# A change to a kernel

A Trainium2 kernel in raw Bass. Each change is traced through the code before it is run; then its result is given, and at the end why.

## The inputs

From the reference program:

~~~python
D_MODEL = 1024
BATCH = 1
SEQ = 512
DEPTH = 2
DEC_BATCH = 8
DEC_SEQ = 8
PAST_LEN = 1024
PAGE_SIZE = 128
POOL_WINDOWS = (2, 4, 8, 16)
POOL_GROUPS = 4
POOL_GROUP_DIM = D_MODEL // 8
D_POOL = POOL_GROUPS * POOL_GROUP_DIM
POOL_BUF = max(POOL_WINDOWS) - 1
HG_HEADS = 4
HG_DK = D_MODEL // 8
HG_DV = D_MODEL // 8
D_HGK = HG_HEADS * HG_DK
D_HG = HG_HEADS * HG_DV
HG_CHUNK = 64
MLA_HEADS = 8
MLA_NOPE = D_MODEL // 16
MLA_ROPE = D_MODEL // 32
MLA_V = D_MODEL // 16
Q_RANK = D_MODEL // 4
KV_RANK = D_MODEL // 8
D_MLA = MLA_HEADS * MLA_V
MLA_SCALE = (MLA_NOPE + MLA_ROPE) ** -0.5
ROPE_THETA = 10000.0
ATTN_BLOCK = 128
D_FF = 2816
CONV_W = 3
D_IN = D_POOL + 2 * D_HGK + 2 * D_HG + Q_RANK + KV_RANK + MLA_ROPE + 3 * D_MODEL
DN_ALPHA = (2 * DEPTH) ** 0.25
DN_BETA = (8 * DEPTH) ** -0.25
LN_EPS = 1e-5
RMS_EPS = 1e-6
kernel_name = 'hybrid_pool_hgrn2_mla_convffn_step'
~~~

The reference program's inputs, by name, type and shape:

~~~text
x_prompt: float32 [1, 512, 1024]
x_sample: float32 [8, 8, 1024]
cache_ckv: float32 [2, 80, 128, 128]
cache_kpe: float32 [2, 80, 128, 32]
state_pool: float32 [2, 8, 15, 512]
state_hgrn: float32 [2, 8, 4, 128, 128]
state_conv: float32 [2, 8, 2, 5632]
page_table: int32 [8, 8]
w_in: float32 [2, 1024, 6048]
pool_w: float32 [2, 4, 128, 128]
pool_scale: float32 [2, 512]
hg_lower_bounds: float32 [2, 512]
hg_norm: float32 [2, 512]
q_norm: float32 [2, 256]
w_uq: float32 [2, 256, 768]
kv_norm: float32 [2, 128]
w_uk: float32 [2, 128, 8, 64]
w_uv: float32 [2, 128, 8, 64]
w_br_pool: float32 [2, 512, 1024]
w_br_hg: float32 [2, 512, 1024]
w_br_mla: float32 [2, 512, 1024]
w_out: float32 [2, 1024, 1024]
ln1_g: float32 [2, 1024]
ln1_b: float32 [2, 1024]
ffn_w_up: float32 [2, 1024, 5632]
ffn_conv_w: float32 [2, 3, 5632]
ffn_conv_b: float32 [2, 5632]
ffn_w_down: float32 [2, 2816, 1024]
ln2_g: float32 [2, 1024]
ln2_b: float32 [2, 1024]
~~~

## The kernel

This version passes the check below. Parts that the changes do not touch are left out, as marked.

~~~python
from contextlib import ExitStack
import concourse.bass as bass
import numpy as np
from concourse import mybir
F32 = mybir.dt.float32
I32 = mybir.dt.int32
ALU = mybir.AluOpType
ACT = mybir.ActivationFunctionType
AX_X = mybir.AxisListType.X
P = 128
D_MODEL = 1024
SEQ = 512
DEPTH = 2
DEC_BATCH = 8
DEC_SEQ = 8
PAST_LEN = 1024
PAGE = 128
N_PAGES = PAST_LEN // PAGE
SAMPLES = DEC_BATCH * DEC_SEQ
T = SEQ + SAMPLES
HALF = T // 2
KD = D_MODEL // P
POOL_GROUPS = 4
POOL_BUF = 15
HEADS = 4
MLA_HEADS = 8
NOPE = 64
ROPE = 32
MLA_V = 64
Q_RANK = 256
KV_RANK = 128
MLA_SCALE = (NOPE + ROPE) ** -0.5
D_FF = 2816
KF = D_FF // P
D_POOL = 512
DN_ALPHA = (2 * DEPTH) ** 0.25
LN_EPS = 1e-5
RMS_EPS = 1e-6
CHUNK = 128
N_PAGE_BUFS = 4
N_CHUNK = SEQ // CHUNK
LEVELS = (1, 2, 4, 8, 16, 32, 64)
SMALL_LEVELS = 3
# ... lines 44 to 56 left out
V_PSCALE, V_LB, V_HGN, V_QN, V_KVN = 0, 4, 12, 16, 18
V_LN1G, V_LN1B, V_LN2G, V_LN2B = 19, 27, 35, 43
V_CW, V_CB = 51, 51 + 3 * 2 * KF
N_VEC = V_CB + 2 * KF
S_UQ, S_POOLW = 0, 2 * 768
S_UK, S_UV = S_POOLW + 512, S_POOLW + 1024
S_VEC = S_POOLW + 1536
N_SMALL = S_VEC + N_VEC
C_MASK = 0
# ... lines 66 to 74 left out
EXT_P = POOL_BUF + SEQ
EXT = EXT_P + DEC_BATCH * (POOL_BUF + DEC_SEQ)
CX_P = 2 + SEQ
CX = CX_P + DEC_BATCH * (2 + DEC_SEQ)
# ... lines 79 to 82 left out
TILE_HGATE = TILE_U + 4
TILE_YPOOL = TILE_HGATE + 4
TILE_SSQ_HG = TILE_YPOOL + 4
TILE_MERGE = TILE_SSQ_HG + 4
TILE_OUT = TILE_MERGE + 6 * KD
TILE_LN1 = TILE_OUT + KD
TILE_UP = TILE_LN1 + 2
TILE_DOWN = TILE_UP + 2 * KF
TILE_LN2 = TILE_DOWN + KD
N_TILES = TILE_LN2 + 2
# ... lines 93 to 100 stand in the diff
    who += [dve] * KD + [dve] * 2
    assert len(who) == N_TILES
# ... lines 103 to 116 left out
ACT_TILES = CONSUMER.count("act")
DVE_TILES = CONSUMER.count("dve")
ROOT_CKV, ROOT_CQ, ROOT_HG, ROOT_LN1, ROOT_LN2, N_ROOTS = 0, 1, 2, 6, 7, 8
N_ATT = MLA_HEADS * N_CHUNK
N_HG = HEADS * (N_CHUNK + 1)
class Signal:
    def __init__(self, sem, per_layer):
# ... lines 124 to 130 stand in the diff
            return ctx.enter_context(nc.sbuf_tensor(name, [parts, cols], dt))
        def sem(name):
            return ctx.enter_context(nc.semaphore(name))
# ... lines 134 to 140 left out
        lq = sb("lq", KD * T)
        logf = lq[:, 0:4 * T].rearrange("p (h t) -> p h t", h=4)
        q_hg = lq[:, 4 * T:8 * T].rearrange("p (h t) -> p h t", h=4)
        rT = lq[:, :].rearrange("p (k t) -> p k t", k=KD)
        kbuf = sb("kbuf", 4 * T)
        k_hg = kbuf[:, :].rearrange("p (h t) -> p h t", h=4)
        ln_sum, ln_sq_sum = kbuf[:, 0:T], kbuf[:, T:2 * T]
        ln_sq = [kbuf[:, 2 * T:3 * T], kbuf[:, 3 * T:4 * T]]
# ... lines 149 to 159 left out
        scores_hg = mreg[:, 4 * T + 256:4 * T + 512].rearrange("p (b k) -> p b k", b=2)
        v_blocks = mreg[0:SAMPLES, 4 * T + 512:4 * T + 1536].rearrange("p (b v) -> p b v", b=DEC_BATCH)
        ckv = sb("ckv", T)
        kpe = sb("kpe", T)
        r1 = sb("r1", KF * T)
# ... lines 165 to 194 left out
        BIG = 4 * SEQ
        lev_sz = BIG + SMALL_LEVELS * T
        level_big = [r1[:, i * lev_sz:i * lev_sz + BIG].rearrange("p (l t) -> p l t", l=4) for i in range(2)]
        level_small = [r1[:, i * lev_sz + BIG:(i + 1) * lev_sz].rearrange("p (l t) -> p l t", l=SMALL_LEVELS)
                       for i in range(2)]
# ... lines 200 to 206 stand in the diff
        gate_sig = [r1[:, i * T:(i + 1) * T] for i in range(2)]
# ... lines 208 to 218 stand in the diff
        pool_hist = r2[:, o:o + 480].rearrange("p (g b c) -> p g b c", g=4, b=DEC_BATCH)
# ... lines 220 to 222 left out
        conv_h = [[r2[:, (4 + 2 * b + x) * CX:(5 + 2 * b + x) * CX] for x in range(2)] for b in range(2)]
# ... lines 224 to 229 stand in the diff
        lb_log = sb("lb_log", 4)
        lb_log1m = sb("lb_log1m", 4)
        end_decay = sb("end_decay", HEADS * 12)[:, :].rearrange("p (h n) -> p h n", h=HEADS)
        stat = sb("stat", 20)
        mask8 = const[:, C_MASK:C_MASK + 1024].rearrange("p (l t) -> p l t", l=8)
# ... lines 235 to 241 left out
        vec = small[:, S_VEC:S_VEC + N_VEC]
        w_uq = small[:, S_UQ:S_UQ + 1536].rearrange("p (k n) -> p k n", k=2)
        w_pool = small[:, S_POOLW:S_POOLW + 512].rearrange("p (g n) -> p g n", g=4)
        w_ukT = small[:, S_UK:S_UK + 512].rearrange("p (j c) -> p j c", j=4)
        w_uv = small[:, S_UV:S_UV + 512].rearrange("p (h v) -> p h v", h=8)
        ps = ctx.enter_context(nc.psum_tensor("ps", [P, 8 * 512], F32))
        bank = [ps[:, i * 512:(i + 1) * 512] for i in range(8)]
# ... lines 249 to 257 left out
        def halves(tile):
            return slot(tile).rearrange("p (a n) -> p a n", a=2)[:, :, 0:HALF]
        def two(ap):
            return ap.rearrange("p (a n) -> p a n", a=2)
        def signal(name, per_layer):
            return Signal(sem(name), per_layer)
# ... lines 264 to 266 left out
        ones_ready = sem("ones_ready")
# ... lines 268 to 275 left out
        small_ready = signal("small_ready", 16)
# ... lines 277 to 283 stand in the diff
        tile_ready = signal("tile_ready", N_TILES)
        tile_act = signal("tile_act", ACT_TILES)
        tile_dve = signal("tile_dve", DVE_TILES)
        lb_log_ready = signal("lb_log_ready", 1)
        lb_in_ready = signal("lb_in_ready", 1)
        prep_dve = signal("prep_dve", 8)
# ... lines 290 to 296 stand in the diff
# ... lines 297 to 331 left out
# ... lines 332 to 337 stand in the diff
        hg_masked = signal("hg_masked", N_HG)
        hg_scores = signal("hg_scores", N_HG)
        hg_turned = signal("hg_turned", N_HG)
        hg_k_rows = signal("hg_k_rows", N_HG)
        hg_o = signal("hg_o", 2 * HEADS)
        hg_o_taken = signal("hg_o_taken", 2 * HEADS)
        hg_upd = signal("hg_upd", HEADS * (N_CHUNK + 2))
        hg_state = signal("hg_state", HEADS * (N_CHUNK + 2))
        hg_sq = signal("hg_sq", HEADS)
        hg_chain = signal("hg_chain", HEADS)
        hg_out = signal("hg_out", HEADS)
        sig_ready = signal("sig_ready", 3 * KD)
# ... lines 350 to 359 stand in the diff
# ... lines 360 to 366 left out
# ... lines 367 to 372 stand in the diff
            sp.dma_start(lb_all[:, :], small_in[0, :, S_VEC + V_LB:S_VEC + V_LB + 8]).then_inc(lb_loaded, 16)
            sp.dma_start(table[:, :], page_table).then_inc(table_ready, 16)
# ... lines 375 to 392 left out
            def load_pages(l, b):
                for j in range(N_PAGES):
                    n = sp.value_load(table[0:1, b * N_PAGES + j:b * N_PAGES + j + 1], min_val=0,
                                      max_val=pages_in.shape[1] - 1)
                    if j == 0 and b >= N_PAGE_BUFS:
                        sp.wait_ge(*smp_pv.at(l, b - N_PAGE_BUFS + 1))
                    elif j == 0 and b >= 2:
# ... lines 400 to 408 stand in the diff
# ... lines 409 to 474 left out
        def _(pe):
# ... lines 476 to 480 left out
            def product(tile, pairs, split=HALF):
                out = slot(tile)
                mm = None
                for a, (lo, hi) in enumerate(((0, split), (split, T))):
                    for k, (w, x) in enumerate(pairs):
                        mm = pe.matmul(out[0:w.shape[-1], a * 512:a * 512 + hi - lo], w, x[:, lo:hi],
                                       start=(k == 0), stop=(k == len(pairs) - 1))
                return mm
# ... lines 489 to 538 left out
            def smp_score(l, b):
# ... lines 540 to 542 left out
                else:
# ... lines 544 to 557 stand in the diff
                pe.matmul(out, ql, ckv[:, t0:t0 + DEC_SEQ], start=True, stop=False)
                pe.matmul(out, qp, kpe[0:ROPE, t0:t0 + DEC_SEQ], start=False, stop=True
# ... lines 560 to 581 left out
            def smp_turn_back(l, b):
# ... lines 583 to 586 left out
                pe.transpose(bank[3][:, 0:P], s_out_rows_all, ident).then_inc(smp_cols.sem, 1)
            def hg_pair_scores(l, n):
# ... lines 589 to 594 stand in the diff
                    pe.wait_ge(*hg_k_rows.at(l, n))
                out = ps[:, 1024 * (n % 2):1024 * (n % 2) + 1024]
# ... lines 597 to 608 left out
            def hg_sums(l, n):
                h, c = divmod(n, N_CHUNK + 1)
                pe.wait_ge(*hg_scores.at(l, n + 1))
                ups = h * (N_CHUNK + 2) + c
                if c < N_CHUNK:
                    t0, t1 = c * P, (c + 1) * P
                    if c == 0 and h >= 1:
                        pe.wait_ge(*hg_o_taken.at(l, 2 * h - 1))
                    mm = pe.matmul(bank[4][:, t0:t1], v_hg[:, c, h * P:(h + 1) * P], scores_hg[:, n % 2, :],
                                   start=True, stop=(c == 0))
                    if ups:
                        pe.wait_ge(*hg_state.at(l, ups))
                    if c:
                        mm = pe.matmul(bank[4][:, t0:t1], state_p[:, h, :], decayed[:, h % 2, 0, t0:t1],
                                       start=False, stop=True)
                    if c == N_CHUNK - 1:
                        mm.then_inc(hg_o.sem, 1)
                    pe.wait_ge(*hg_k_rows.at(l, n + 1))
                    pe.matmul(bank[7][:, 0:P], k_rows[:, n % 2, :], v_hg[:, c, h * P:(h + 1) * P],
                              start=True, stop=True).then_inc(hg_upd.sem, 1)
                    return
                if h >= 1:
                    pe.wait_ge(*hg_o_taken.at(l, 2 * h))
                else:
                    pe.wait_ge(*state_s_ready.at(l, 16))
                pe.matmul(bank[5][:, 0:SAMPLES], v_hg[0:SAMPLES, 4, h * P:(h + 1) * P],
                          scores_hg[0:SAMPLES, n % 2, 0:SAMPLES], start=True, stop=False)
                for b in range(DEC_BATCH):
                    t0 = SEQ + b * DEC_SEQ
                    mm = pe.matmul(bank[5][:, b * DEC_SEQ:(b + 1) * DEC_SEQ], state_s[:, b, h, :],
                                   decayed[:, h % 2, 0, t0:t0 + DEC_SEQ], start=False, stop=(b == DEC_BATCH - 1))
                mm.then_inc(hg_o.sem, 1)
                pe.wait_ge(*hg_k_rows.at(l, n + 1))
                pe.wait_ge(*blocks_ready.at(l, h + 1))
                for part in range(2):
                    pe.wait_ge(*hg_state.at(l, ups + part))
                    pe.matmul(bank[7][:, :], k_rows[0:SAMPLES, n % 2, :], v_blocks[:, 4 * part:4 * part + 4, :],
                              start=True, stop=True).then_inc(hg_upd.sem, 1)
# ... lines 647 to 672 left out
            with pe.Fori(0, DEPTH) as l:
# ... lines 674 to 783 left out
# ... lines 784 to 797 stand in the diff
                pe.wait_ge(*hg_state.at(l, HEADS * (N_CHUNK + 2)))
                for h in range(HEADS):
# ... lines 800 to 839 left out
                pe.wait_ge(*taken_at(l, TILE_LN2 + 1))
                pe.sem_inc(layer_done.sem, 1)
# ... lines 842 to 847 stand in the diff
            act.activation(lb_tmp[:, 8:16], lb_tmp[:, 0:8], ACT.Exp).then_inc(lb_exp, 1)
# ... lines 849 to 859 left out
            def att_take(l, n):
# ... lines 861 to 864 left out
# ... lines 865 to 873 stand in the diff
                if j >= 2:
# ... lines 875 to 884 stand in the diff
# ... lines 885 to 895 left out
                act.activation(lb_log1m[:, :], lb_tmp[:, 4:8], ACT.Ln).then_inc(lb_log_ready.sem, 1)
                for j in range(4):
# ... lines 898 to 905 stand in the diff
                act.activation(prep[0], prep[0], ACT.Ln, bias=1.0).then_inc(prep_act.sem, 1)
# ... lines 907 to 949 left out
                for b in range(DEC_BATCH + 2):
# ... lines 951 to 964 left out
                    if 1 <= b <= DEC_BATCH:
                        act.wait_ge(*smp_pv.at(l, b))
# ... lines 967 to 972 stand in the diff
                    act.activation(decayed[:, h % 2, 1, :], decayed[:, h % 2, 1, :], ACT.Exp).then_inc(lev_exp.sem, 1)
                    act.activation(end_decay[:, h, 0:4],
# ... lines 975 to 991 left out
                for n in range(N_HG):
# ... lines 993 to 1000 left out
                    if c == 0 and h >= 1:
                        act.wait_ge(*hg_o_taken.at(l, 2 * h))
                        act.activation(logf[:, h - 1, :], q_hg[:, h - 1, :], ACT.Square).then_inc(hg_sq.sem, 1)
# ... lines 1004 to 1010 stand in the diff
# ... lines 1011 to 1045 left out
                act.wait_ge(*layer_done.at(l, 10))
# ... lines 1047 to 1052 stand in the diff
            dve.memset(ones[:, :], 1.0).then_inc(ones_ready, 1)
# ... lines 1054 to 1068 left out
            dve.tensor_tensor(lb_all[:, 4:8], lb_tmp[:, 12:16], lb_tmp[:, 4:8], ALU.mult).then_inc(lb_ready, 1)
# ... lines 1070 to 1077 stand in the diff
                ins = dve.stream_shuffle(rope_tmp, src, swap)
                return ins, count + 1
# ... lines 1080 to 1098 left out
            def att_normalise(l, n):
                keys = (n % N_CHUNK + 1) * P
                dve.wait_ge(*att_exp.at(l, n + 1))
                if n >= 3:
                    dve.wait_ge(*att_probs.at(l, n - 2))
                dve.reciprocal(att_stat(n, 3), att_stat(n, 2)).then_inc(att_recip.sem, 1)
                dve.wait_ge(*att_recip.at(l, n + 1))
                dve.tensor_scalar(probs[:, n % 3, 0:keys], probs[:, n % 3, 0:keys], att_stat(n, 3), None,
                                  ALU.mult).then_inc(att_probs.sem, 1)
# ... lines 1108 to 1110 left out
            def residual(l, which, j):
                tile = (TILE_OUT, TILE_DOWN)[which] + j
                dve.wait_ge(*tile_ready.at(l, tile + 1))
                dve.scalar_tensor_tensor(out=two(rT[:, j, :]), in0=two(xT[:, j, :]), scalar=DN_ALPHA,
# ... lines 1115 to 1142 stand in the diff
# ... lines 1143 to 1146 left out
                dve.tensor_scalar(lb_tmp[:, 4:8], lb_tmp[:, 8:12], -1.0, 1.0, ALU.mult, ALU.add
                                  ).then_inc(chain_dve.sem, 1)
# ... lines 1149 to 1169 stand in the diff
                                             in1=rs_c, op0=ALU.mult, op1=ALU.mult).then_inc(cq_normed.sem, 1)
                dve.wait_ge(*taken_at(l, TILE_KPE))
# ... lines 1172 to 1220 left out
                for h in range(MLA_HEADS):
                    g = ROPE * (h % 4)
                    ins = dve.tensor_copy(qpe_s[:, :, h, :],
                                          qpe[g:g + ROPE, h // 4, SEQ:T].rearrange("p (b t) -> p b t", b=DEC_BATCH))
                ins.then_inc(qpe_s_ready.sem, 1)
                dve.wait_ge(const_ready, 16)
# ... lines 1227 to 1235 stand in the diff
                def smp_stats(b):
# ... lines 1237 to 1276 left out
                for g in range(POOL_GROUPS):
# ... lines 1278 to 1281 left out
                    for a in range(g + 1):
                        first = 2 * lag - 1
                        dve.tensor_tensor(win[a % 2][:, first:EXT], src[:, first:EXT], src[:, first - lag:EXT - lag],
                                          ALU.add).then_inc(pool_win.sem, 1)
# ... lines 1286 to 1294 stand in the diff
                    dve.wait_ge(*pool_fix.at(l, 2 * g + 1))
# ... lines 1296 to 1307 left out
                for g in range(POOL_GROUPS):
                    dve.wait_ge(*tile_ready.at(l, TILE_YPOOL + g + 1))
                    dve.wait_ge(*pool_fix.at(l, 2 * g + 2))
                    dve.wait_ge(*pool_d_ready.at(l, g + 1))
# ... lines 1312 to 1372 stand in the diff
                    dve.wait_ge(*hg_o_taken.at(l, 2 * h + 2))
# ... lines 1374 to 1438 left out
        def _(pool):
# ... lines 1440 to 1461 stand in the diff
                    ins = pool.tensor_tensor(to_end[:, lo:hi].rearrange("p (n b) -> p n b", b=w),
                                             src[:, :, w - 1:w].broadcast_to([P, (hi - lo) // w, w]), src,
                                             ALU.subtract)
# ... lines 1465 to 1476 stand in the diff
# ... lines 1477 to 1498 left out
            with pool.Fori(0, DEPTH) as l:
# ... lines 1500 to 1512 left out
                for m in range(3 * KD):
# ... lines 1514 to 1517 left out
                    pool.wait_ge(*taken_at(l, TILE_MERGE + 2 * m + 1))
# ... lines 1519 to 1531 stand in the diff
                for u in range(2):
                    for x in range(2):
                        ins = pool.memset(conv_x[u][x][:, 0:2], 0.0)
                ins.then_inc(conv_zero.sem, 1)
                with pool.Fori(0, KF // 2) as i:
# ... lines 1537 to 1546 left out
                    for u in range(2):
                        for x in range(2):
# ... lines 1549 to 1554 left out
                            ins = pool.tensor_copy(
                                vbuf[:, bass.ds(i * 36 + base + f * 18 + 2, 16)].rearrange("p (b c) -> p b c",
                                                                                         b=DEC_BATCH),
# ... lines 1558 to 1564 stand in the diff
# ... lines 1565 to 1576 left out
    pool, hq, hf, hi, hgate, cq, ckv, kpe = (w_in[:, :, pts[i]:pts[i + 1]] for i in range(8))
# ... lines 1578 to 1611 left out
        for part in range(2):
# ... lines 1613 to 1647 left out
    for v, half in enumerate(LEVELS):
# ... lines 1649 to 1667 left out
def kernel(**inputs):
    import concourse.bacc as bacc
    from concourse.bass_utils import run_bass_kernel_spmd
    a = {k: np.asarray(v) for k, v in inputs.items()}
# ... lines 1672 to 1684 stand in the diff
        "conv_state": (a["state_conv"].reshape(DEPTH, DEC_BATCH, 2, 2 * KF, P).transpose(0, 4, 3, 1, 2)
# ... lines 1686 to 1699 left out
    ckv = r["ckv_o"].transpose(0, 2, 1)
# ... lines 1701 to 1713 left out
    return tuple(np.ascontiguousarray(v) for v in out)
~~~

## The check

Each version is built for the chip and then run in the instruction-level simulator with its race detector on. The run must end, and the outputs must be finite and agree with the reference within bounds. A version can fail by a data race, a semaphore race, a deadlock, NaN or inf, wrong values, a read of memory that it has not written, or a refusal by the build. The simulator fills memory that was never written with NaN and refuses most reads of bytes that still belong to an earlier tile.

## Change 1, to the kernel above

~~~diff
--- before.py
+++ after.py
@@ -93,8 +93,8 @@
 def tile_consumers():
     act = "act"
     dve = "dve"
-    who = [act] * 6 + [dve] * 2 + [act] * 6 + [act] * 2 + [dve] * 5 + [act] * 4 + [dve] * 2 + [act] * 8
-    who += [act] * 8 + [dve] * 4 + [dve] * 4
+    who = [act] * 16 + [dve] * 5 + [act] * 4 + [dve] * 2 + [act] * 8
+    who += [act] * 8 + [dve] * 4 + [act] * 4
     who += [act, dve] * (3 * KD)
     who += [dve] * KD + [dve] * 2
     who += [act] * (2 * KF)
@@ -124,7 +124,7 @@
         self.sem, self.per_layer = sem, per_layer
     def at(self, l, count):
         return self.sem, l * self.per_layer + count
-def build(nc, xT_in, w_stream, small_in, const_in, pages_in, kpe_pages_in, page_table, pool_state,
+def build(nc, xT_in, w_stream, small_in, const_in, pages_in, page_table, pool_state,
           hgrn_state, conv_state, yT, ckv_out, kpe_out, pool_out, hgrn_p_out, hgrn_s_out, conv_out):
     with ExitStack() as ctx:
         def sb(name, cols, parts=P, dt=F32):
@@ -200,7 +200,7 @@
         o = 2 * lev_sz
         state_s = r1[:, o:o + 4096].rearrange("p (b h v) -> p b h v", b=DEC_BATCH, h=HEADS)
         win = [r1[:, o:o + EXT], r1[:, o + EXT:o + 2 * EXT]]
-        pool_d = [r1[:, o + 2 * EXT + i * T:o + 2 * EXT + (i + 1) * T] for i in range(2)]
+        pool_d = [r1[:, o + 2 * EXT + i * T:o + 2 * EXT + (i + 1) * T] for i in range(4)]
         o += 4096
         masked = r1[:, o:o + 1024].rearrange("p (l t) -> p l t", l=8)
         assert o + 1024 <= KF * T
@@ -208,11 +208,10 @@
         gated = [r1[:, (2 + i) * T:(3 + i) * T] for i in range(2)]
         o_mla = sb("o_mla", 4 * T)[:, :].rearrange("p (j t) -> p j t", j=4)
         sq_c = [o_mla[:, i, :] for i in range(3)]
-        rs_c = o_mla[:, 3, :]
+        rs_c, rs_kv = o_mla[:, 3, :], r1[:, 13 * T:14 * T]
         r2 = sb("r2", 6176)
         page_at = [r2[:, 0:3072], r2[:, 3072:6144], r1[:, MLA_HEADS * SEQ:MLA_HEADS * SEQ + 3072], mreg[:, 0:3072]]
-        page = [ap[:, 0:2048].rearrange("p (j x c) -> p j x c", j=N_PAGES, x=2) for ap in page_at]
-        kpe_page = [ap[0:ROPE, 2048:3072] for ap in page_at]
+        page = [ap.rearrange("p (j x c) -> p j x c", j=N_PAGES, x=3) for ap in page_at]
         ext = r2[:, 0:4 * EXT].rearrange("p (g t) -> p g t", g=4)
         hg_gate = r2[:, 4 * EXT:4 * EXT + 4 * T].rearrange("p (h t) -> p h t", h=4)
         o = 4 * EXT + 4 * T
@@ -224,6 +223,7 @@
         state_p = sb("state_p", 4 * P)[:, :].rearrange("p (h v) -> p h v", h=4)
         qpe_s = sb("qpe_s", MLA_HEADS * SAMPLES, ROPE)[:, :].rearrange("p (b h t) -> p b h t", b=DEC_BATCH, h=MLA_HEADS)
         zero = sb("zero", 1)
+        rms_eps = sb("rms_eps", 1)
         pool_tick = sb("pool_tick", 1)
         lb_all = sb("lb_all", 8)
         lb_tmp = sb("lb_tmp", 16)
@@ -277,7 +277,7 @@
         pool_hist_ready = signal("pool_hist_ready", 16)
         conv_hist_ready = signal("conv_hist_ready", 16)
         state_s_ready = signal("state_s_ready", 16)
-        page_ready = [signal(f"page_ready{i}", 256 * DEC_BATCH // N_PAGE_BUFS) for i in range(N_PAGE_BUFS)]
+        page_ready = [signal(f"page_ready{i}", 16 * N_PAGES * DEC_BATCH // N_PAGE_BUFS) for i in range(N_PAGE_BUFS)]
         latents_stored = signal("latents_stored", 32)
         mixer_stored = signal("mixer_stored", 32)
         tails_stored = signal("tails_stored", 32)
@@ -290,7 +290,8 @@
         prep_act = signal("prep_act", 4)
         sq_ready = signal("sq_ready", 3)
         chain_dve = signal("chain_dve", 13)
-        reciprocals = signal("reciprocals", N_ROOTS)
+        var_ready = signal("var_ready", 2)
+        logs = signal("logs", 2)
         roots = signal("roots", N_ROOTS)
         ckv_normed = signal("ckv_normed", 1)
         cq_normed = signal("cq_normed", 2)
@@ -332,6 +333,8 @@
         lev_diff = signal("lev_diff", HEADS)
         lev_exp = signal("lev_exp", HEADS)
         lev_ready = signal("lev_ready", HEADS)
+        big_diff = signal("big_diff", HEADS - 2)
+        big_ready = signal("big_ready", HEADS - 2)
         end_ready = signal("end_ready", HEADS)
         blocks_ready = signal("blocks_ready", HEADS)
         hg_pairs = signal("hg_pairs", N_HG)
@@ -350,10 +353,10 @@
         merge_add = signal("merge_add", 2 * KD)
         sq_r_ready = signal("sq_r_ready", 2 * KD)
         sum_ready = signal("sum_ready", 2 * 2 * (KD - 2))
-        ln_chain = signal("ln_chain", 2 * 3)
+        ln_chain = signal("ln_chain", 2)
         ln_mul = signal("ln_mul", 2 * KD)
-        ln_shift_even = signal("ln_shift_even", KD)
-        ln_shift_odd = signal("ln_shift_odd", KD)
+        ln_centred_even = signal("ln_centred_even", KD)
+        ln_centred_odd = signal("ln_centred_odd", KD)
         x_new = signal("x_new", 2 * KD)
         conv_zero = signal("conv_zero", 1)
         ticks = signal("ticks", 1 + 5 * (KF // 2))
@@ -367,6 +370,32 @@
         block = ctx.enter_context(nc.Block())
         def taken_at(l, tile):
             return (tile_act if CONSUMER[tile] == "act" else tile_dve).at(l, taken(tile))
+        def parts(ap, half):
+            v = ap.rearrange("p (n b) -> p n b", b=2 * half)
+            return v[:, :, 0:half], v[:, :, half:2 * half], v[:, :, half - 1:half]
+        def levels(h, first=0, end=len(LEVELS)):
+            for v in range(first, end):
+                half = LEVELS[v]
+                if v < SMALL_LEVELS:
+                    yield half, level_small[h % 2][:, v, :], T
+                else:
+                    yield half, level_big[h % 2][:, v - SMALL_LEVELS, :], SEQ
+        def level_differences(eng, h, first, end):
+            for half, out, n in levels(h, first, end):
+                lo, hi, _ = parts(out, half)
+                llo, lhi, mid = parts(logf[:, h, 0:n], half)
+                mid = mid.broadcast_to([P, n // (2 * half), half])
+                eng.tensor_tensor(hi, lhi, mid, ALU.subtract)
+                ins = eng.tensor_tensor(lo, mid, llo, ALU.subtract)
+            return ins
+        def level_scaled(eng, h, first, end):
+            for half, out, n in levels(h, first, end):
+                lo, hi, _ = parts(out, half)
+                klo, _, _ = parts(k_hg[:, h, 0:n], half)
+                _, qhi, _ = parts(q_hg[:, h, 0:n], half)
+                eng.tensor_tensor(hi, hi, qhi, ALU.mult)
+                ins = eng.tensor_tensor(lo, lo, klo, ALU.mult)
+            return ins
         @block.sync
         def _(sp):
             sp.dma_start(xT, xT_in).then_inc(x_ready, 16)
@@ -400,9 +429,6 @@
                         sp.wait_ge(*att_pv.at(l, MLA_HEADS))
                     sp.dma_start(page[b % N_PAGE_BUFS][:, j, :, :].rearrange("p x c -> p (x c)"),
                                  pages_in[bass.ds(l, 1), bass.ds(n, 1), :, :].rearrange("a b p n -> (a b p) n")
-                                 ).then_inc(page_ready[b % N_PAGE_BUFS].sem, 16)
-                    sp.dma_start(kpe_page[b % N_PAGE_BUFS][:, j * PAGE:(j + 1) * PAGE],
-                                 kpe_pages_in[bass.ds(l, 1), bass.ds(n, 1), :, :].rearrange("a b p n -> (a b p) n")
                                  ).then_inc(page_ready[b % N_PAGE_BUFS].sem, 16)
             with sp.Fori(0, DEPTH) as l:
                 load(l, 0)
@@ -544,14 +570,14 @@
                     pe.wait_ge(*att_exp.at(l, N_ATT))
                     pe.wait_ge(*att_turned_taken.at(l, N_ATT))
                     pe.wait_ge(*att_out_taken.at(l, MLA_HEADS // 2))
-                pe.wait_ge(*page_ready[b % N_PAGE_BUFS].at(l, 256 * (b // N_PAGE_BUFS + 1)))
+                pe.wait_ge(*page_ready[b % N_PAGE_BUFS].at(l, 16 * N_PAGES * (b // N_PAGE_BUFS + 1)))
                 t0 = SEQ + b * DEC_SEQ
                 ql = q_lat_s[:, b, :, :].rearrange("p h t -> p (h t)")
                 qp = qpe_s[:, b, :, :].rearrange("p h t -> p (h t)")
                 for part in range(2):
                     out = bank[s + part][0:64, :]
                     pe.matmul(out, ql, page[b % N_PAGE_BUFS][:, 4 * part:4 * part + 4, 1, :], start=True, stop=False)
-                    pe.matmul(out, qp, kpe_page[b % N_PAGE_BUFS][:, 512 * part:512 * part + 512], start=False, stop=True)
+                    pe.matmul(out, qp, page[b % N_PAGE_BUFS][0:ROPE, 4 * part:4 * part + 4, 2, :], start=False, stop=True)
                 out = bank[s + 2][0:64, 0:DEC_SEQ]
                 if b >= 2:
                     pe.wait_ge(*smp_new_taken.at(l, b - 1))
@@ -589,6 +615,8 @@
                 h, c = divmod(n, N_CHUNK + 1)
                 if c == 0:
                     pe.wait_ge(*lev_ready.at(l, h + 1))
+                    if h >= 2:
+                        pe.wait_ge(*big_ready.at(l, h - 1))
                 if n >= 2:
                     pe.wait_ge(*hg_masked.at(l, n - 1))
                 if n >= 1:
@@ -784,14 +812,18 @@
                 for g in range(POOL_GROUPS):
                     pe.wait_ge(*taken_at(l, TILE_YPOOL + g - 4))
                     pe.wait_ge(*pool_d_ready.at(l, g + 1))
-                    product(TILE_YPOOL + g, [(w_pool[:, g, :], pool_d[g % 2])]).then_inc(tile_ready.sem, 1)
+                    product(TILE_YPOOL + g, [(w_pool[:, g, :], pool_d[g])]).then_inc(tile_ready.sem, 1)
                 for g in range(4):
                     pe.wait_ge(*taken_at(l, TILE_YPOOL + g))
                 hg_pair_scores(l, 0)
                 for n in range(N_HG):
+                    late = n + 1 in (2 * (N_CHUNK + 1), 3 * (N_CHUNK + 1))
+                    if late:
+                        hg_sums(l, n)
                     if n + 1 < N_HG:
                         hg_pair_scores(l, n + 1)
-                    hg_sums(l, n)
+                    if not late:
+                        hg_sums(l, n)
                 pe.wait_ge(*hg_masked.at(l, N_HG))
                 pe.wait_ge(*hg_o_taken.at(l, 2 * HEADS))
                 pe.wait_ge(*hg_k_rows.at(l, N_HG))
@@ -842,6 +874,7 @@
         @block.scalar
         def _(act):
             act.sem_inc(layer_done.sem, 1)
+            act.wait_ge(ones_ready, 1)
             act.wait_ge(x_ready, 16)
             act.dma_start(const[:, :], const_in).then_inc(const_ready, 16)
             act.wait_ge(lb_exp, 1)
@@ -865,9 +898,12 @@
                 copy(probs_t[:, 0:i + 1, i * P:(i + 1) * P],
                      bank[2 + n % 2].rearrange("p (j t) -> p j t", j=4)[:, 0:i + 1, :]
                      ).then_inc(att_turned_taken.sem, 1)
-            def root(l, n, ap):
-                act.wait_ge(*reciprocals.at(l, n + 1))
-                act.activation(ap, ap, ACT.Sqrt).then_inc(roots.sem, 1)
+            def root_of_mean(l, n, tile, size, ap):
+                act.wait_ge(*tile_ready.at(l, tile + 1))
+                act.activation(two(ap), halves(tile), ACT.Ln, bias=rms_eps[:, :], scale=1.0 / size
+                               ).then_inc(tile_act.sem, 1)
+                act.wait_ge(*taken_at(l, tile))
+                act.activation(ap, ap, ACT.Exp, scale=-0.5).then_inc(roots.sem, 1)
             def residual_square(l, which, j):
                 act.wait_ge(*taken_at(l, (TILE_OUT, TILE_DOWN)[which] + j))
                 c = which * KD + j
@@ -875,10 +911,13 @@
                     act.wait_ge(*sum_ready.at(l, 2 * (which * (KD - 2) + max(j - 2, 1))))
                 act.activation(ln_sq[j % 2], rT[:, j, :], ACT.Square).then_inc(sq_r_ready.sem, 1)
             def norm_scale(l, which):
-                root(l, ROOT_LN1 + which, ln_sq_sum)
+                act.wait_ge(*var_ready.at(l, which + 1))
+                act.activation(ln_sq_sum, ln_sq_sum, ACT.Ln).then_inc(logs.sem, 1)
+                act.wait_ge(*logs.at(l, which + 1))
+                act.activation(ln_sq_sum, ln_sq_sum, ACT.Exp, scale=-0.5).then_inc(roots.sem, 1)
                 g, b = ((V_LN1G, V_LN1B), (V_LN2G, V_LN2B))[which]
                 for j in range(KD):
-                    act.wait_ge(*(ln_shift_odd if j % 2 else ln_shift_even).at(l, which * KD // 2 + j // 2 + 1))
+                    act.wait_ge(*ln_mul.at(l, which * KD + j + 1))
                     act.activation(xT[:, j, :], rT[:, j, :], ACT.Identity, bias=vec[:, b + j:b + j + 1],
                                    scale=vec[:, g + j:g + j + 1]).then_inc(x_new.sem, 1)
             with act.Fori(0, DEPTH) as l:
@@ -898,8 +937,8 @@
                     act.wait_ge(*tile_ready.at(l, TILE_HF[j] + 1))
                     copy(two(logf[:, j, :]), halves(TILE_HF[j])).then_inc(tile_act.sem, 1)
                     if j == 1:
-                        root(l, ROOT_CKV, rs_c)
-                        root(l, ROOT_CQ, rs_c)
+                        root_of_mean(l, ROOT_CKV, TILE_SSQ_CKV, KV_RANK, rs_kv)
+                        root_of_mean(l, ROOT_CQ, TILE_SSQ_CQ, Q_RANK, rs_c)
                 act.wait_ge(*prep_dve.at(l, 1))
                 act.activation(prep[0], prep[0], ACT.Exp).then_inc(prep_act.sem, 1)
                 act.wait_ge(*prep_act.at(l, 1))
@@ -967,6 +1006,8 @@
                         copy(s_out_rows, bank[7][0:64, 0:P]).then_inc(smp_rows.sem, 1)
                 def decays(h):
                     act.wait_ge(*lev_diff.at(l, h + 1))
+                    if h >= 2:
+                        act.wait_ge(*big_diff.at(l, h - 1))
                     act.activation(level_small[h % 2], level_small[h % 2], ACT.Exp)
                     act.activation(level_big[h % 2], level_big[h % 2], ACT.Exp)
                     act.activation(decayed[:, h % 2, 0, :], logf[:, h, :], ACT.Exp)
@@ -1004,7 +1045,7 @@
                 act.wait_ge(*hg_o_taken.at(l, 2 * HEADS))
                 act.activation(logf[:, HEADS - 1, :], q_hg[:, HEADS - 1, :], ACT.Square).then_inc(hg_sq.sem, 1)
                 for h in range(HEADS):
-                    root(l, ROOT_HG + h, logf[:, h, :])
+                    root_of_mean(l, ROOT_HG + h, TILE_SSQ_HG + h, P, logf[:, h, :])
                 act.wait_ge(*hg_masked.at(l, N_HG))
                 act.wait_ge(*hg_pairs.at(l, N_HG))
                 for m in range(6):
@@ -1047,6 +1088,7 @@
         @block.vector
         def _(dve):
             dve.memset(zero[:, :], 0.0)
+            dve.memset(rms_eps[:, :], RMS_EPS)
             for ap in s_probs_all:
                 dve.memset(ap[64:P, 0:PAGE], 0.0)
             dve.memset(s_out_rows_all[64:P, :], 0.0)
@@ -1070,8 +1112,6 @@
             dve.memset(lb_all[:, 0:4], 0.0).then_inc(lb_ready, 1)
             dve.wait_ge(lb_ready, 5)
             dve.wait_ge(const_ready, 16)
-            def inverse_root(l, n, ap):
-                dve.reciprocal(ap, ap).then_inc(reciprocals.sem, 1)
             def turn(l, src, out, count):
                 swap = list(range(16, 32)) + list(range(16))
                 dve.tensor_tensor(out, src, two(cos), ALU.mult).then_inc(chain_dve.sem, 1)
@@ -1115,28 +1155,24 @@
                                          in1=halves(tile), op0=ALU.mult, op1=ALU.add).then_inc(tile_dve.sem, 1)
             def norm(l, which):
                 tile = (TILE_LN1, TILE_LN2)[which]
-                mean, rstd, shift = ln_sum, ln_sq_sum, ln_sq[0]
-                c = 3 * which
-                dve.wait_ge(*tile_ready.at(l, tile + 1 + 1))
+                mean, rstd, mean_sq = ln_sum, ln_sq_sum, ln_sq[0]
+                dve.wait_ge(*tile_ready.at(l, tile + 1))
                 dve.tensor_scalar(two(mean), halves(tile), 1.0 / D_MODEL, None, ALU.mult).then_inc(tile_dve.sem, 1)
                 dve.wait_ge(*taken_at(l, tile))
-                dve.tensor_tensor(shift, mean, mean, ALU.mult).then_inc(ln_chain.sem, 1)
-                dve.wait_ge(*ln_chain.at(l, c + 1))
+                dve.tensor_tensor(mean_sq, mean, mean, ALU.mult).then_inc(ln_chain.sem, 1)
+                dve.wait_ge(*ln_chain.at(l, which + 1))
+                dve.wait_ge(*tile_ready.at(l, tile + 1 + 1))
                 dve.scalar_tensor_tensor(out=two(rstd), in0=halves(tile + 1), scalar=1.0 / D_MODEL,
-                                         in1=two(shift), op0=ALU.mult, op1=ALU.subtract).then_inc(tile_dve.sem, 1)
+                                         in1=two(mean_sq), op0=ALU.mult, op1=ALU.subtract).then_inc(tile_dve.sem, 1)
                 dve.wait_ge(*taken_at(l, tile + 1))
-                dve.tensor_scalar(rstd, rstd, 0.0, LN_EPS, ALU.max, ALU.add).then_inc(ln_chain.sem, 1)
-                dve.wait_ge(*ln_chain.at(l, c + 2))
-                inverse_root(l, ROOT_LN1 + which, rstd)
+                dve.tensor_scalar(rstd, rstd, 0.0, LN_EPS, ALU.max, ALU.add).then_inc(var_ready.sem, 1)
+                for j in range(0, KD, 2):
+                    ins = dve.tensor_tensor(rT[:, j, :], rT[:, j, :], mean, ALU.subtract)
+                    ins.then_inc(ln_centred_even.sem, 1)
                 dve.wait_ge(*roots.at(l, ROOT_LN1 + which + 1))
-                dve.scalar_tensor_tensor(out=shift, in0=mean, scalar=-1.0, in1=rstd, op0=ALU.mult,
-                                         op1=ALU.mult).then_inc(ln_chain.sem, 1)
-                dve.wait_ge(*ln_chain.at(l, c + 3))
                 for j in range(KD):
+                    dve.wait_ge(*(ln_centred_odd if j % 2 else ln_centred_even).at(l, which * KD // 2 + j // 2 + 1))
                     dve.tensor_tensor(rT[:, j, :], rT[:, j, :], rstd, ALU.mult).then_inc(ln_mul.sem, 1)
-                    if j % 2 == 0:
-                        dve.wait_ge(*ln_mul.at(l, which * KD + j + 1))
-                        dve.tensor_tensor(rT[:, j, :], rT[:, j, :], shift, ALU.add).then_inc(ln_shift_even.sem, 1)
             with dve.Fori(0, DEPTH) as l:
                 dve.tensor_copy(lb_tmp[:, 8:12], lb_all[:, bass.ds(l * 4, 4)]).then_inc(chain_dve.sem, 1)
                 dve.wait_ge(*chain_dve.at(l, 1))
@@ -1149,21 +1185,10 @@
                 dve.wait_ge(*chain_dve.at(l, 4))
                 dve.sem_inc(lb_in_ready.sem, 1)
                 dve.wait_ge(*small_ready.at(l, 16))
-                dve.wait_ge(*tile_ready.at(l, TILE_SSQ_CKV + 1))
-                dve.tensor_scalar(two(rs_c), halves(TILE_SSQ_CKV), 1.0 / KV_RANK, RMS_EPS, ALU.mult, ALU.add
-                                  ).then_inc(tile_dve.sem, 1)
-                dve.wait_ge(*taken_at(l, TILE_SSQ_CKV))
-                inverse_root(l, ROOT_CKV, rs_c)
                 dve.wait_ge(*roots.at(l, ROOT_CKV + 1))
                 dve.wait_ge(*taken_at(l, TILE_CKV))
-                dve.scalar_tensor_tensor(out=ckv[:, :], in0=ckv[:, :], scalar=vec[:, V_KVN:V_KVN + 1], in1=rs_c,
+                dve.scalar_tensor_tensor(out=ckv[:, :], in0=ckv[:, :], scalar=vec[:, V_KVN:V_KVN + 1], in1=rs_kv,
                                          op0=ALU.mult, op1=ALU.mult).then_inc(ckv_normed.sem, 1)
-                dve.wait_ge(*ckv_normed.at(l, 1))
-                dve.wait_ge(*tile_ready.at(l, TILE_SSQ_CQ + 1))
-                dve.tensor_scalar(two(rs_c), halves(TILE_SSQ_CQ), 1.0 / Q_RANK, RMS_EPS, ALU.mult, ALU.add
-                                  ).then_inc(tile_dve.sem, 1)
-                dve.wait_ge(*taken_at(l, TILE_SSQ_CQ))
-                inverse_root(l, ROOT_CQ, rs_c)
                 dve.wait_ge(*roots.at(l, ROOT_CQ + 1))
                 for j in range(2):
                     dve.scalar_tensor_tensor(out=cq[:, j, :], in0=cq[:, j, :], scalar=vec[:, V_QN + j:V_QN + j + 1],
@@ -1227,9 +1252,9 @@
                 att_stats(l, 0)
                 att_stats(l, 1)
                 for n in range(N_ATT):
+                    att_normalise(l, n)
                     if n + 2 < N_ATT:
                         att_stats(l, n + 2)
-                    att_normalise(l, n)
                     if n >= 3 * N_CHUNK - 1 and n % (2 * N_CHUNK) == N_CHUNK - 1:
                         take_head_pair(l, n // (2 * N_CHUNK) - 1)
                 take_head_pair(l, MLA_HEADS // 2 - 1)
@@ -1286,9 +1311,7 @@
                         step += 1
                         dve.wait_ge(*pool_win.at(l, step))
                         src, lag = win[a % 2], 2 * lag
-                    if g >= 2:
-                        dve.wait_ge(*tile_ready.at(l, TILE_YPOOL + g - 1))
-                    d = pool_d[g % 2]
+                    d = pool_d[g]
                     e = ext[:, g, :]
                     dve.tensor_tensor(d[:, 0:16], src[:, POOL_BUF:POOL_BUF + 16], inv_cnt[:, g, :], ALU.mult
                                       ).then_inc(pool_fix.sem, 1)
@@ -1312,61 +1335,68 @@
                     dve.tensor_scalar(two(ext[:, g, 0:T]), halves(TILE_YPOOL + g),
                                       vec[:, V_PSCALE + g:V_PSCALE + g + 1], None, ALU.mult
                                       ).then_inc(tile_dve.sem, 1)
+                def pair_sums(n):
+                    h, c = divmod(n, N_CHUNK + 1)
+                    w, nl = (P, 8) if c < N_CHUNK else (SAMPLES, 1 + SMALL_LEVELS)
+                    dve.wait_ge(*hg_pairs.at(l, n + 1))
+                    if n >= 1:
+                        dve.wait_ge(*hg_scores.at(l, n))
+                    raw = ps[0:w, 1024 * (n % 2):1024 * (n % 2) + 1024].rearrange("p (l t) -> p l t", l=8)
+                    dve.tensor_tensor(masked[0:w, 0:nl, 0:w], raw[:, 0:nl, 0:w], mask8[0:w, 0:nl, 0:w],
+                                      ALU.mult).then_inc(hg_masked.sem, 1)
+                    dve.wait_ge(*hg_masked.at(l, n + 1))
+                    if n >= 2:
+                        m = n - 2
+                        dve.wait_ge(*hg_upd.at(l, m // 5 * 6 + m % 5 + 1))
+                    dve.tensor_reduce(scores_hg[0:w, n % 2, 0:w],
+                                      masked[0:w, 0:nl, 0:w].rearrange("p l t -> p t l"), AX_X, ALU.add
+                                      ).then_inc(hg_scores.sem, 1)
+                def update(n):
+                    h, c = divmod(n, N_CHUNK + 1)
+                    ups = h * (N_CHUNK + 2) + c
+                    if c == 0:
+                        dve.wait_ge(*end_ready.at(l, h + 1))
+                    if c == N_CHUNK - 1:
+                        dve.wait_ge(*hg_o.at(l, 2 * h + 1))
+                        dve.tensor_copy(q_hg[:, h, 0:SEQ], bank[4]).then_inc(hg_o_taken.sem, 1)
+                    if c < N_CHUNK:
+                        dve.wait_ge(*hg_upd.at(l, ups + 1))
+                        if c == 0:
+                            ins = dve.tensor_copy(state_p[:, h, :], bank[7][:, 0:P])
+                        else:
+                            ins = dve.scalar_tensor_tensor(
+                                out=state_p[:, h, :], in0=state_p[:, h, :], scalar=end_decay[:, h, c:c + 1],
+                                in1=bank[7][:, 0:P], op0=ALU.mult, op1=ALU.add)
+                        ins.then_inc(hg_state.sem, 1)
+                        dve.wait_ge(*hg_state.at(l, ups + 1))
+                    else:
+                        dve.wait_ge(*hg_o.at(l, 2 * h + 2))
+                        dve.tensor_copy(q_hg[:, h, SEQ:T], bank[5][:, 0:SAMPLES]).then_inc(hg_o_taken.sem, 1)
+                        for part in range(2):
+                            dve.wait_ge(*hg_upd.at(l, ups + part + 1))
+                            for x in range(4):
+                                b = 4 * part + x
+                                ins = dve.scalar_tensor_tensor(
+                                    out=state_s[:, b, h, :], in0=state_s[:, b, h, :],
+                                    scalar=end_decay[:, h, 4 + b:5 + b], in1=bank[7][:, x * P:(x + 1) * P],
+                                    op0=ALU.mult, op1=ALU.add)
+                            ins.then_inc(hg_state.sem, 1)
                 for n in range(N_HG + 1):
-                    if n < N_HG:
-                        h, c = divmod(n, N_CHUNK + 1)
-                        w, nl = (P, 8) if c < N_CHUNK else (SAMPLES, 1 + SMALL_LEVELS)
-                        dve.wait_ge(*hg_pairs.at(l, n + 1))
-                        if n >= 1:
-                            dve.wait_ge(*hg_scores.at(l, n))
-                        raw = ps[0:w, 1024 * (n % 2):1024 * (n % 2) + 1024].rearrange("p (l t) -> p l t", l=8)
-                        dve.tensor_tensor(masked[0:w, 0:nl, 0:w], raw[:, 0:nl, 0:w], mask8[0:w, 0:nl, 0:w],
-                                          ALU.mult).then_inc(hg_masked.sem, 1)
-                        dve.wait_ge(*hg_masked.at(l, n + 1))
-                        if n >= 2:
-                            m = n - 2
-                            dve.wait_ge(*hg_upd.at(l, m // 5 * 6 + m % 5 + 1))
-                        dve.tensor_reduce(scores_hg[0:w, n % 2, 0:w],
-                                          masked[0:w, 0:nl, 0:w].rearrange("p l t -> p t l"), AX_X, ALU.add
-                                          ).then_inc(hg_scores.sem, 1)
-                    if n >= 1:
-                        h, c = divmod(n - 1, N_CHUNK + 1)
-                        ups = h * (N_CHUNK + 2) + c
-                        if c == 0:
-                            dve.wait_ge(*end_ready.at(l, h + 1))
-                        if c == N_CHUNK - 1:
-                            dve.wait_ge(*hg_o.at(l, 2 * h + 1))
-                            dve.tensor_copy(q_hg[:, h, 0:SEQ], bank[4]).then_inc(hg_o_taken.sem, 1)
-                        if c < N_CHUNK:
-                            dve.wait_ge(*hg_upd.at(l, ups + 1))
-                            if c == 0:
-                                ins = dve.tensor_copy(state_p[:, h, :], bank[7][:, 0:P])
-                            else:
-                                ins = dve.scalar_tensor_tensor(
-                                    out=state_p[:, h, :], in0=state_p[:, h, :], scalar=end_decay[:, h, c:c + 1],
-                                    in1=bank[7][:, 0:P], op0=ALU.mult, op1=ALU.add)
-                            ins.then_inc(hg_state.sem, 1)
-                            dve.wait_ge(*hg_state.at(l, ups + 1))
-                        else:
-                            dve.wait_ge(*hg_o.at(l, 2 * h + 2))
-                            dve.tensor_copy(q_hg[:, h, SEQ:T], bank[5][:, 0:SAMPLES]).then_inc(hg_o_taken.sem, 1)
-                            for part in range(2):
-                                dve.wait_ge(*hg_upd.at(l, ups + part + 1))
-                                for x in range(4):
-                                    b = 4 * part + x
-                                    ins = dve.scalar_tensor_tensor(
-                                        out=state_s[:, b, h, :], in0=state_s[:, b, h, :],
-                                        scalar=end_decay[:, h, 4 + b:5 + b], in1=bank[7][:, x * P:(x + 1) * P],
-                                        op0=ALU.mult, op1=ALU.add)
-                                ins.then_inc(hg_state.sem, 1)
-                for h in range(HEADS):
-                    tile = TILE_SSQ_HG + h
-                    rs = logf[:, h, :]
-                    dve.wait_ge(*tile_ready.at(l, tile + 1))
-                    dve.tensor_scalar(two(rs), halves(tile), 1.0 / P, RMS_EPS, ALU.mult, ALU.add
-                                      ).then_inc(tile_dve.sem, 1)
-                    dve.wait_ge(*taken_at(l, tile))
-                    inverse_root(l, ROOT_HG + h, rs)
+                    h, c = divmod(n, N_CHUNK + 1)
+                    late = n < N_HG and c == 0 and h >= 2
+                    if late:
+                        update(n - 1)
+                    if n < N_HG and not late:
+                        pair_sums(n)
+                    if n >= 1 and not late:
+                        update(n - 1)
+                    if c == 0 and 1 <= h < HEADS - 1:
+                        level_differences(dve, h + 1, SMALL_LEVELS, len(LEVELS)).then_inc(big_diff.sem, 1)
+                    if late:
+                        pair_sums(n)
+                    if c == N_CHUNK and 1 <= h < HEADS - 1:
+                        dve.wait_ge(*lev_exp.at(l, h + 2))
+                        level_scaled(dve, h + 1, SMALL_LEVELS, len(LEVELS)).then_inc(big_ready.sem, 1)
                 for h in range(HEADS):
                     rs = logf[:, h, :]
                     dve.wait_ge(*roots.at(l, ROOT_HG + h + 1))
@@ -1440,22 +1470,8 @@
             pool.sem_inc(layer_done.sem, 1)
             pool.sem_inc(ticks.sem, 1)
             pool.wait_ge(ones_ready, 1)
-            def parts(ap, half):
-                v = ap.rearrange("p (n b) -> p n b", b=2 * half)
-                return v[:, :, 0:half], v[:, :, half:2 * half], v[:, :, half - 1:half]
-            def levels(h):
-                for v, half in enumerate(LEVELS):
-                    if v < SMALL_LEVELS:
-                        yield half, level_small[h % 2][:, v, :], T
-                    else:
-                        yield half, level_big[h % 2][:, v - SMALL_LEVELS, :], SEQ
             def differences(l, h):
-                for half, out, n in levels(h):
-                    lo, hi, _ = parts(out, half)
-                    llo, lhi, mid = parts(logf[:, h, 0:n], half)
-                    mid = mid.broadcast_to([P, n // (2 * half), half])
-                    pool.tensor_tensor(hi, lhi, mid, ALU.subtract)
-                    pool.tensor_tensor(lo, mid, llo, ALU.subtract)
+                level_differences(pool, h, 0, len(LEVELS) if h < 2 else SMALL_LEVELS)
                 to_end = decayed[:, h % 2, 1, :]
                 for lo, hi, w in ((0, SEQ, CHUNK), (SEQ, T, DEC_SEQ)):
                     src = logf[:, h, lo:hi].rearrange("p (n b) -> p n b", b=w)
@@ -1465,12 +1481,7 @@
                 ins.then_inc(lev_diff.sem, 1)
             def scaled(l, h):
                 pool.wait_ge(*lev_exp.at(l, h + 1))
-                for half, out, n in levels(h):
-                    lo, hi, _ = parts(out, half)
-                    klo, _, _ = parts(k_hg[:, h, 0:n], half)
-                    _, qhi, _ = parts(q_hg[:, h, 0:n], half)
-                    pool.tensor_tensor(hi, hi, qhi, ALU.mult)
-                    pool.tensor_tensor(lo, lo, klo, ALU.mult)
+                level_scaled(pool, h, 0, len(LEVELS) if h < 2 else SMALL_LEVELS)
                 pool.tensor_tensor(decayed[:, h % 2, 0, :], decayed[:, h % 2, 0, :], q_hg[:, h, :], ALU.mult)
                 pool.tensor_tensor(decayed[:, h % 2, 1, :], decayed[:, h % 2, 1, :], k_hg[:, h, :], ALU.mult
                                    ).then_inc(lev_ready.sem, 1)
@@ -1519,13 +1530,14 @@
                     if b == 2:
                         pool.wait_ge(*merge_add.at(l, c))
                     pool.tensor_tensor(mT[:, j, :], mT[:, j, :], gated[c % 2], ALU.add).then_inc(merge_add.sem, 1)
-                def shifts(which):
+                def centre(which):
                     for j in range(1, KD, 2):
-                        pool.wait_ge(*ln_chain.at(l, 3 * which + 3))
-                        pool.wait_ge(*ln_mul.at(l, which * KD + j + 1))
-                        pool.tensor_tensor(rT[:, j, :], rT[:, j, :], ln_sq[0], ALU.add).then_inc(ln_shift_odd.sem, 1)
+                        if j == 1:
+                            pool.wait_ge(*taken_at(l, (TILE_LN1, TILE_LN2)[which]))
+                        pool.tensor_tensor(rT[:, j, :], rT[:, j, :], ln_sum, ALU.subtract
+                                           ).then_inc(ln_centred_odd.sem, 1)
                 accumulate(l, 0)
-                shifts(0)
+                centre(0)
                 pool.wait_ge(*mixer_stored.at(l, 32))
                 pool.wait_ge(*conv_hist_ready.at(l, 16))
                 tick(ticks.at(l, 1))
@@ -1558,7 +1570,7 @@
                                 cx[:, CX_P:CX].rearrange("p (b c) -> p b c", b=DEC_BATCH)[:, :, DEC_SEQ:])
                         ins.then_inc(conv_last_put.sem, 1)
                 accumulate(l, 1)
-                shifts(1)
+                centre(1)
                 pool.drain().then_inc(layer_done.sem, 1)
                 pool.wait_ge(*layer_done.at(l, 10))
 def tiles_of(w):
@@ -1672,13 +1684,14 @@
     n_phys = a["cache_ckv"].shape[1]
     x = np.concatenate([a["x_prompt"].reshape(SEQ, D_MODEL), a["x_sample"].reshape(SAMPLES, D_MODEL)])
     ckv_pages = a["cache_ckv"]
+    kpe_pages = np.zeros((DEPTH, n_phys, P, PAGE), np.float32)
+    kpe_pages[:, :, 0:ROPE, :] = a["cache_kpe"].transpose(0, 1, 3, 2)
     arrays = {
         "xT_in": x.T.reshape(KD, P, T).transpose(1, 0, 2),
         "w_stream": lay_out_weights(a),
         "small_in": lay_out_small(a),
         "const_in": shape_constants(),
-        "pages_in": np.concatenate([ckv_pages, ckv_pages.transpose(0, 1, 3, 2)], axis=3),
-        "kpe_pages_in": a["cache_kpe"].transpose(0, 1, 3, 2),
+        "pages_in": np.concatenate([ckv_pages, ckv_pages.transpose(0, 1, 3, 2), kpe_pages], axis=3),
         "page_table": a["page_table"].astype(np.int32).reshape(1, -1),
         "pool_state": a["state_pool"].reshape(DEPTH, DEC_BATCH, POOL_BUF, 4, P).transpose(0, 4, 3, 1, 2),
         "hgrn_state": a["state_hgrn"].transpose(0, 3, 1, 2, 4).reshape(DEPTH, P, -1),
~~~

### Trace

1. The hunks, in order.
 - `tile_consumers`: SSQ_CKV, SSQ_CQ and SSQ_HG tiles move from dve to act.
 - `build` loses `kpe_pages_in`; `pages_in` gets a third 128-column plane; `page_ready` totals halve.
 - `pool_d` grows to 4 buffers in r1; `rs_kv = r1[:, 13*T:14*T]` is new; `rms_eps` is new.
 - Signals: `reciprocals` goes; `var_ready`, `logs`, `big_diff`, `big_ready` and `ln_centred_*` arrive; `ln_chain` becomes 2.
 - Level helpers are hoisted and take an engine. PE gets the `late` ordering and a `big_ready` wait.
 - ACT: `root_of_mean` is Ln then Exp(-0.5); `norm_scale` likewise.
 - DVE: `norm` is centred first; the loop is split into `pair_sums`/`update`; the attention order is swapped.
 - Pool: only small levels for h >= 2; `centre` replaces `shifts`.

2. Consumer count. Old list: 6+2+6+2+5+4+2+8, new: 16+5+4+2+8; both 35. The old first 16 are act 6, dve 2, act 8, so the two dve entries are the CKV/CQ sums. The second line keeps 16 and only its last 4 become act. The total is unchanged, and `ACT_TILES` is computed by `count`. ACT's increments must follow tile order: is the CKV sum taken at tile 6 or 7? The `root` calls stood after j==1 of the HF loop. The new calls increment `tile_act` after the copies of `TILE_HF[0]` and `TILE_HF[1]`. If those HF tiles preceded the sums in the stream, order holds; the map `TILE_HF` is in omitted lines. A list `[act]*6,[dve]*2,[act]*6` fits CKV, CQ, KPE-like tiles and two HF before the sums. For the sums of heads: `TILE_SSQ_HG` precedes `TILE_MERGE`, and ACT runs roots before the `for m in range(6)` loop. Order agrees.

3. Page loading. Each page now has one DMA of 384 columns: 16 per page, 8 pages, 128 per sample. Per layer each buffer serves 2 samples: 16*8*8/4 = 256; the waits are 128*(b//4+1), that is 128 and 256. The buffer is 3072 = 8*3*128. The host supplies axis 3 of 128+128+128, and `kpe_pages[:, :, 0:ROPE, :]` is the [32,128] transpose. PE reads `page[...][0:ROPE, 4*part:4*part+4, 2, :]`, K = 32 against `qp` at partition 0, N = 512. Are the bytes exclusive? `page_at` regions always held 3072 columns, but kpe formerly wrote only 32 partitions of 2048:3072. Now 128 partitions are written, in r1 at 4096 to 7168, mreg 0:3072 and r2. Other occupants already had their columns on 0:32 overwritten, so the time-sharing was ordered for those partitions with the same columns; engine instructions run over all partitions, so the same waits cover the rest.

4. `pool_d`. `lev_sz` = 2048 + 3*576 = 3776; o = 7552. EXT = 15+512+8*23 = 711. pool_d starts at 7552+1422 = 8974 and four of them end at 11278. `state_s` occupies 7552:11648, so all four lie inside it; masked starts at 11648. Does the state_s load wait for pool_d's readers? It already had to wait for win and pool_d[0..1]. The load's wait is omitted; readers of pool_d are PE's YPOOL products, the last being g = 3. A load that waited for all YPOOL tiles covers all. An old load ending at pool_d[1] read by g=3 must have waited for product 3 as well, and products complete in order on PE. Closed. The lost DVE wait for count `TILE_YPOOL + g - 1` is not needed, since no buffer is reused.

5. `rs_kv` is r1[7488:8064]. Who else owns those bytes at that time? `level_small[1]` ends at 7552, `win[0]` starts at 7552 to 8263, and `state_s` too. At latent time, the former layer's `up` activations (KF*T = 12672) end with the down projection, ordered by `layer_done`. The pages at 4096:7168 come later. The reader is the ckv_normed op on DVE; win is written by DVE later, and probs come after q projections. `prep` in omitted lines might lie in r1: the Trainium skill does not say, and the printed lines show no overlap. Is rs_c still guarded? ROOT_CQ writes rs_c = o_mla[:,3]; CKV no longer does, so the old `ckv_normed` wait falls away legitimately. `sq_c` holds 0..2.

6. `root_of_mean` operands: Ln with bias `rms_eps[:, :]`, scale 1/size; PSUM read of halves, out two(ap). The [128,1] bias is written by DVE memset before `ones_ready`; ACT now waits `ones_ready` 1. Is the memset of rms_eps complete when ones' memset signals? The `ones` memset, `dve.memset(ones...)`, stands after the hunk: hunk lines 1088 to 1094 place rms_eps, then s_probs_all, s_out_rows_all, and then comes ones. The increment comes later on the same in-order queue, where the ScalarE/VectorE queues are strict FIFO, and `zero` is published the same way to Pool. It closes.

7. ROOT_HG: ACT writes logf[:,h,:] while PE's sums read the squares in it; `tile_ready` of SSQ_HG+h means that product finished. Then Exp waits `taken_at`. DVE waits `roots` 3+h. Counts: CKV 1, CQ 2, HG 3..6, LN1 7, LN2 8; `roots` per layer 8. Closes.

8. LN. PE's LN1 tile carries the sum; `tile_ready` tile+1 then tile+2. DVE centring: evens use mean after `taken_at(tile)`, done; but is rT being read? ACT squares rT into ln_sq and PE sums that. Is ln_sq[0] overwritten as `mean_sq` safely? mean_sq is written after `tile_ready(tile+1)` only, while formerly the wait was tile+2. If LN's second tile reads ln_sq[0], PE must finish that first. Which sources feed it? `sum_ready` counts 2*2*(KD-2), so Pool accumulates `ln_sum` and `ln_sq_sum` in SBUF:

   `act.wait_ge(*sum_ready.at(l, 2 * (which * (KD - 2) + max(j - 2, 1))))`

   The square of j may be consumed by `accumulate`.

9. Sums per j: KD-2 = 6 steps of two per norm, a count short of 7 additions by one, so at least one addend might go straight to PE as another pair of the product. With 8 values, first add covers j = 0,1, then j=2..6 gives 6 steps, leaving j = 7 for PE: ones by ln_sum plus ones by rT[7]; ones by ln_sq_sum plus ones by ln_sq[1]. So the last square, j = 7, sits in ln_sq[1], and ln_sq[0] is last read by Pool at j = 6. The LN1 first tile needs all sum_ready for ln_sum. Does it imply Pool's ln_sq addition of j=6?

10. Pool's two additions per j: if ln_sum's is issued before ln_sq's, PE's first tile may wait only for the ln_sum increment (11 of 12), and the square's addition could still read ln_sq[0] while DVE writes mean_sq. The accumulate body and PE wait are in omitted lines. Likewise, mean overwrites ln_sum, read by PE in tile one, finished. Pool and DVE centre rT[7] (odd) after `taken_at(tile)`: tile one read rT[7], done; ACT's square of j=7 read rT[7]. Is that ordered? Pool's `centre` at j=7 writes rT[7] after DVE took tile LN1, which says only that PE's sum finished; the square of j=7 by ACT is awaited only by PE's second tile.

11. Test that: ACT squares j=7 after `taken_at(TILE_OUT+7)`, as PE's sum does. Tile one could thus be ready before the square ends, unless PE waits for `sq_r_ready` first. For j = 6 DVE centres evens: the square of 6 was read by ACT earlier. Pool's last addition for square 6 waits sq_r_ready, and Pool is itself later in `centre`, so rT[6] may matter only for DVE. The order in which PE waits is in left-out lines, so the printed lines neither prove nor refute the overlap; the rewrite put the `tile_ready` wait for tile+2 deliberately later.

12. HGRN ordering. At n=10 (h=2,c=0), late: DVE update(9), level_differences? The condition c==0 and 1<=h<3: at n=5 and n=10, for head 2 and 3. At n=5 (h=1): pair_sums(5), update(4), then differences for head 2 into level_big[0]. Its readers were head 0's pair scores, last n=3; `hg_pairs` 4 was waited by pair_sums(3). Logf 2 is ready: logf is written before level_diff by scan. ACT decays(2) waits big_diff 1, then exp. At n=9, DVE waits lev_exp 3 and scales; PE pair scores(10) waits big_ready 1.

13. Deadlock test: PE n=9 is late (n+1=10): hg_sums(9) before scores(10). hg_sums(9) needs hg_scores 10, from pair_sums(9), run before scaling. Its inner `hg_state` wait for part 1 needs update(9)'s... the n=9 DVE trip does pair_sums(9), update(8), then scales, then at n=10 update(9), then pair_sums(10). PE's `hg_o` and `hg_upd` feed update(9); consistent. lev_exp 3 needs ACT decays(2), needing lev_diff 3 by Pool after head 0 is finished; ACT placement in `for n in range(N_HG)` must precede its n=10 waits. ACT at c==0,h>=1 waits hg_o_taken 2h: at n=10, 4, from update(9). Decays(2) must be issued before; formerly before scores(10) as well. `lev_ready` on PE likewise gated it. Closes at head 3: n=14, 15 similarly.

14. Attention swap: att_normalise(n) before att_stats(n+2). PE scores for n+2 need slots freed by `att_exp` of n-1, and stats n, n+1 are already out. Normalise(0) waits att_exp 1, from stats 0. No cycle.

15. Weighed: the riskiest new accesses are the early centring of rT[7] and mean_sq against the late square path. Nothing printed shows that path unordered, and everything countable agrees. The line meant to close it is `dve.wait_ge(*tile_ready.at(l, tile + 1))`, through PE's omitted waits. The forecast is a pass, with a data race as the remaining risk.

Verdict before the run: it passes the check (chance of passing: 62 in 100).

### Result

The version failed with a data race.

~~~text
RaceCondition: Single-core race (core 0)
WRITE(lq) without proper synchronization with prior op READ(lq) which is Activation instruction #249, but this WRITE is only synchronized with Activation instructions through #248.
Prior Instruction I-5677 : ACT Activation wait:S[sum_ready]>=R[Activation_tmp_5406] out=[dt.float32@kbuf_set+1728:[[2304, 128], [1, 576]]] in=[dt.float32@lq_set+4032:[[4608, 128], [1, 576]], 0, 1, 0] func=ActivationFunctionType.Square  update:S[sq_r_ready]++1
Current Instruction I-8041 :  PL TensorTensor out=[dt.float32@lq_set+4032:[[4608, 128], [1, 576]]] in=[dt.float32@lq_set+4032:[[4608, 128], [1, 576]], dt.float32@kbuf_set:[[2304, 128], [1, 576]]] op=AluOpType.subtract  update:S[ln_centred_odd]++1
~~~

## Trying a fix

Steps 10 and 11 found this fault. Offset 4032 in `lq_set` is 7*576, `rT[:, 7, :]`; I-5677, Activation #249, is the square of j = 7, and I-8041 is `centre`'s subtract. Pool knows ACT only through #248. Pool needs a `sq_r_ready` wait; DVE's evens follow tile two.

~~~diff
--- before.py
+++ after.py
@@ -1535,4 +1535,6 @@
                         if j == 1:
                             pool.wait_ge(*taken_at(l, (TILE_LN1, TILE_LN2)[which]))
+                        if j == KD - 1:
+                            pool.wait_ge(*sq_r_ready.at(l, (which + 1) * KD))
                         pool.tensor_tensor(rT[:, j, :], rT[:, j, :], ln_sum, ALU.subtract
                                            ).then_inc(ln_centred_odd.sem, 1)
~~~

`residual_square` raises `sq_r_ready` once per j, so the waits for 8 and 16 cover the square of j = 7 in each norm. That square needs nothing from `centre`, so no cycle arises, and the next layer's increments follow `layer_done`. `mean_sq` in `ln_sq[0]` drew no report although it likely ran before I-8041. The remaining risk is a later fault, in the feed-forward part or in layer two, that the early stop hid. Chance of passing: 80 in 100.

The patched version passed the check.

The run confirms that the wait on `sq_r_ready` closes the pair in each norm, at 8 and 16, and that nothing later trips the check; the patched version was not run on a chip. It cures the fault and gives up just the overlap of the j = 7 subtract with its own square. The forecast's order for `mean_sq` is a guess; what keeps `ln_sq[0]` safe lies in left-out lines, and the pass is its only evidence.

## Why change 1 failed

A sum orders a later overwrite only behind the reads made by it or before it on its own engine and those that its engine's waits before it cover. The mean's tile does not need the last square. PE's waits before that sum are left out; that they do not cover the square is read from the report, which has Pool synchronised with ACT only through #248. The removed `shifts` waited for `ln_chain` at `3 * which + 3`, behind the second sum, which needs every square. The rule is the checker's; the Trainium skill's architecture page calls unsynchronised access by independent engines to one memory a real hazard.

The trace in hindsight. Step 11 is where the trace went wrong. Steps 10 and 11 reach the exact pair and note that the square "is awaited only by PE's second tile". Step 11 then lets the suspicion go as neither proved nor refuted, and step 15 turns that into "Nothing printed shows that path unordered".

The printed diff gave the missing weight. The deleted `pool.wait_ge(*ln_chain.at(l, 3 * which + 3))` lay behind the wait for `tile + 1 + 1`, and `centre` has only a new wait, for the first tile. No list of the waits lost with `shifts` was made.

Step 10 is also false where it says that "Pool and DVE centre rT[7]": only Pool centres the odd columns. Step 8 is incomplete about the even ones: DVE centres them after the `var_ready` instruction, behind `tile_ready` for `tile + 1 + 1` as well as `taken_at(tile)`. Step 3 rests on a premise that is too wide, "engine instructions run over all partitions": `dve.memset(ap[64:P, 0:PAGE], 0.0)` touches only the upper 64, so old waits for partitions 0 to 31 do not by themselves cover the rest; the run reported no fault there. The second suspicion, `mean_sq` in `ln_sq[0]` after the first tile only, also stands in the patched version, and the check did not object to it there.

To carry over. When an in-place write moves from after the second of two reductions to after the first, list the waits that the old block held and ask which engine's read of the same columns only the second reduction had covered.
